# A change to a kernel

A Trainium2 kernel in Tile. Each change is traced through the code before it is run; then its result is given, and at the end why.

## The inputs

From the reference program:

~~~python
D_MODEL = 1024
BATCH = 1
SEQ = 1024
DEPTH = 2
DEC_BATCH = 8
DEC_SEQ = 1
PAST_LEN = 8192
PAGE_SIZE = 128
H_RET = 4
RET_DK = 128
RET_DV = 128
RET_W = H_RET * RET_DV
RET_CHUNK = 128
GM_GROUPS = 4
GM_CH = 128
GM_W = GM_GROUPS * GM_CH
GMLP_CHUNK = 128
MIX_W = RET_W + GM_W
IN_W = 4 * RET_W + 2 * GM_W
D_FF = 2048
CONV_W = 3
ROPE_BASE = 10000.0
EPS = 1e-6
kernel_name = "hybrid_retention_gmlp_convffn_step"
_drawn_inputs = setup_inputs
def setup_inputs(seed: int = 0) -> dict:
    key = jax.random.key(seed)
    ks = jax.random.split(key, 24)
    def nrm(k, shape, s):
        return jax.random.normal(k, shape, jnp.float32) * s
    D = D_MODEL
    return {
        "x_prompt": nrm(ks[0], (BATCH, SEQ, D), 1.0),
        "x_sample": nrm(ks[1], (DEC_BATCH, DEC_SEQ, D), 1.0),
        "state_ret": nrm(ks[2], (DEPTH, DEC_BATCH, H_RET, RET_DK, RET_DV), 0.5),
        "state_conv": nrm(ks[3], (DEPTH, DEC_BATCH, CONV_W - 1, 2 * D_FF), 1.0),
        "c_prompt": nrm(ks[4], (BATCH, D), 1.0),
        "c_sample": nrm(ks[5], (DEC_BATCH, D), 1.0),
        "w_ada": nrm(ks[6], (DEPTH, D, 6 * D), D ** -0.5),
        "b_ada": nrm(ks[7], (DEPTH, 6 * D), 0.01),
        "g_mix": 1.0 + nrm(ks[8], (DEPTH, D), 0.01),
        "w_in": nrm(ks[9], (DEPTH, D, IN_W), D ** -0.5),
        "ret_gn_gain": 1.0 + nrm(ks[10], (DEPTH, RET_W), 0.01),
        "gmlp_ln_gain": 1.0 + nrm(ks[11], (DEPTH, GM_W), 0.01),
        "w_s": nrm(ks[12], (DEPTH, GM_GROUPS, GMLP_CHUNK, GMLP_CHUNK), GMLP_CHUNK ** -0.5),
        "b_s": 1.0 + nrm(ks[13], (DEPTH, GM_GROUPS, GMLP_CHUNK), 0.1),
        "w_out": nrm(ks[14], (DEPTH, MIX_W, D), MIX_W ** -0.5),
        "g_ffn": 1.0 + nrm(ks[15], (DEPTH, D), 0.01),
        "w_up": nrm(ks[16], (DEPTH, D, 2 * D_FF), D ** -0.5),
        "conv_w": nrm(ks[17], (DEPTH, CONV_W, 2 * D_FF), CONV_W ** -0.5),
        "conv_b": nrm(ks[18], (DEPTH, 2 * D_FF), 0.01),
        "w_down": nrm(ks[19], (DEPTH, D_FF, D), D_FF ** -0.5),
        "g_final": 1.0 + nrm(ks[20], (D,), 0.01),
    }
def setup_inputs(seed=0):
    import zlib
    import numpy as np
    out = dict(_drawn_inputs(seed))
    spreads = {}
    factors = {'g_mix': 5.33,
     'ret_gn_gain': 8.0,
     'gmlp_ln_gain': 5.633,
     'g_ffn': 5.493,
     'conv_b': 7.856,
     'g_final': 5.91}
    for name, (base, spread) in spreads.items():
        noise = np.random.default_rng([zlib.crc32(name.encode()), seed]).standard_normal(out[name].shape)
        drawn = base * np.exp(spread * noise) if base else spread * noise
        out[name] = __import__('jax').numpy.asarray(drawn.astype(out[name].dtype))
    for name, factor in factors.items():
        out[name] = (out[name] * factor).astype(out[name].dtype)
    return out
~~~

## The kernel

This version passes the check below. Parts that the changes do not touch are left out, as marked.

~~~python
from contextlib import ExitStack
import concourse.bass as bass
import concourse.tile as tile
from concourse import mybir
from concourse._compat import with_exitstack
F32 = mybir.dt.float32
F32R = mybir.dt.float32r
I32 = mybir.dt.int32
ACTF = mybir.ActivationFunctionType
ALU = mybir.AluOpType
AX = mybir.AxisListType
DEPTH = 2
D = 1024
SEQ = 1024
NB = 8
T = SEQ + NB
CW = 344
NC3 = 3
KT = 8
DFF = 2048
EPS = 1e-6
PAST = 8192
SLOT = T + 2
NSLOT = 23
QW = CW // 4
RS = 64.0 / 9.0
GAMMA = [1.0 - 2.0 ** (-5.0 - h) for h in range(4)]
P_GMIX, P_GFFN, P_GN, P_LN, P_CW, P_CB, P_ADA, P_W00, P_B0, NPAR = 0, 8, 16, 20, 24, 120, 152, 200, 204, 208
OUT_GROUPS = ((0, 1, 4), (5, 2), (3, 6, 7))
DOWN_GROUPS = ((0, 1), (2, 3), (4, 5), (6, 7), (8, 9, 10), (11, 12), (13, 14, 15))
DOWN_AFTER = {2: 0, 4: 1, 6: 2, 8: 3, 11: 4, 15: 5}
GROUPS3 = ((0, 1, 2), (3, 4, 5), (6, 7))
ORDER = (2, 0, 1)
RAW = 2
BUDGET = 2
ADA = (1, 0, 2, 3, 4, 5)
KB = 1.31
class Task:
    def __init__(self, gen, after, prio):
        self.gen, self.after, self.prio = gen, after, prio
        self.ready, self.done = 0, False
class Side:
    def __init__(self):
        self.q, self.now = [], 0
    def add(self, gen, after=(), prio=1):
        t = Task(gen, tuple(after), prio)
        i = 0
        while i < len(self.q) and self.q[i].prio <= prio:
            i += 1
        self.q.insert(i, t)
        return t
# ... lines 52 to 64 left out
    def drain(self, *tasks):
        while not all(t.done for t in tasks):
            self.tick(0.5)
# ... lines 68 to 73 left out
):
    nc = tc.nc
    cp = ctx.enter_context(tc.tile_pool(name="const", bufs=1))
    lp = ctx.enter_context(tc.tile_pool(name="layer", bufs=1))
    tp = ctx.enter_context(tc.tile_pool(name="slots", bufs=NSLOT))
    sp = ctx.enter_context(tc.tile_pool(name="small", bufs=2))
    pb = ctx.enter_context(tc.tile_pool(name="pbank", bufs=8, space=bass.MemoryType.PSUM))
    dp = ctx.enter_context(tc.tile_pool(name="dram", bufs=2, space=bass.MemoryType.DRAM))
    side = Side()
    count = [0]
    def slot(name, dt=F32):
        count[0] += 1
        return tp.tile([128, SLOT], dt, tag="t", name=f"{name}_{count[0]}")
    def bank(name):
        count[0] += 1
        return pb.tile([128, 512], F32, tag="bank", name=f"{name}_{count[0]}")
    def big():
        return bank("big")
    def sps():
        return bank("side")
    def small(shape, name, bufs=2):
        count[0] += 1
        return sp.tile(shape, F32, tag=name, name=f"{name}_{count[0]}", bufs=bufs)
    def v3(t, off=0):
        return t[:, off:off + T].rearrange("p (c n) -> p c n", c=NC3)
    ident = cp.tile([128, 128], F32, name="ident")
    ones_m = cp.tile([128, 32], F32, name="ones_m")
    qms = [cp.tile([128, 8, 32], F32, name=f"qm{i}") for i in range(1)]
    tri = cp.tile([128, 128], F32, name="tri")
    dec = cp.tile([128, 16], F32, name="dec")
    pars = cp.tile([128, DEPTH, NPAR], F32, name="pars")
    gf = cp.tile([128, 8], F32, name="gf")
    X = cp.tile([128, KT, T], F32, name="X")
    XS = cp.tile([128, KT, NB], F32, name="XS")
    ACS = cp.tile([128, KT, NB], F32, name="ACS")
    Hh = cp.tile([128, KT, T + 2], F32R, name="Hh")
    Hl = cp.tile([128, KT, T + 2], F32R, name="Hl")
    Hhf = Hh.bitcast(F32)
    vrows = cp.tile([128, DEPTH, 4, NB], F32, name="vrows")
    craw = slot("craw")[:, 0:256].rearrange("p (k b) -> p k b", k=KT)
    scond = cp.tile([128, KT, 32], F32, name="scond")
    pieces, units = [], []
    for l in range(DEPTH):
        def add(*aps):
            pieces.extend(aps)
            units.append(len(aps))
        def head(h):
            return [w_in[l, m] for m in (8 + h, 4 + h, h, 12 + h)]
        def group(g):
            return [w_in[l, 20 + g], w_in[l, 16 + g]]
        def rows(w, groups):
            o = 0
            for g in groups:
                yield [w[l, o + i] for i in range(len(g))]
                o += len(g)
# ... lines 129 to 147 left out
    def split(t, n):
        hi, lo = slot("hi", F32R), slot("lo", F32R)
        nc.scalar.activation(out=hi[:, 0:n], in_=t[:, 0:n], func=ACTF.Copy)
        nc.vector.tensor_tensor(out=lo[:, 0:n], in0=t[:, 0:n], in1=hi.bitcast(F32)[:, 0:n], op=ALU.subtract)
        return hi, lo
    class Weights:
        def __init__(self):
            self.raw, self.split = {}, {}
            self.issued = self.started = self.done = self.n = self.unit = 0
        def issue(self, upto):
            while self.issued < min(upto, len(pieces)):
                t = slot("raw")
                nc.sync.dma_start(out=t[:, 0:1024], in_=pieces[self.issued])
                self.raw[self.issued] = t
                self.issued += 1
        def high(self):
            i = self.started
            self.issue(i + 1)
            hi = slot("hi", F32R)
            nc.scalar.activation(out=hi[:, 0:1024], in_=self.raw[i][:, 0:1024], func=ACTF.Copy)
            self.split[i] = [hi]
            self.started += 1
            self.issue(self.started + RAW)
        def low(self):
            i = self.done
            lo = slot("lo", F32R)
            nc.vector.tensor_tensor(
                out=lo[:, 0:1024], in0=self.raw.pop(i)[:, 0:1024], in1=self.split[i][0].bitcast(F32)[:, 0:1024],
                op=ALU.subtract)
            self.split[i].append(lo)
            self.done += 1
        def prepare(self):
            if self.started == self.done:
                self.high()
            self.low()
        def ahead(self):
            if self.done < self.started:
                self.low()
            if self.unit < len(units) and self.started < min(self.n + units[self.unit], len(pieces)):
                self.high()
        def get(self, lazy=0):
            k = units[self.unit]
            while self.done < self.n + k - lazy:
                self.prepare()
            r = range(self.n, self.n + k)
            self.n += k
            self.unit += 1
            return r
        def __getitem__(self, i):
            while self.done <= i:
                self.prepare()
            return self.split[i]
        def tile(self, unit, t):
            hi, lo = self[unit[t // 8]]
            c = (t % 8) * 128
            return hi[:, c:c + 128], lo[:, c:c + 128]
    W = Weights()
    def mm3(out, whi, wlo, rhi, rlo, start, stop):
        nc.tensor.matmul(out, whi, rhi, start=start, stop=False)
        nc.tensor.matmul(out, whi, rlo, start=False, stop=False)
        nc.tensor.matmul(out, wlo, rhi, start=False, stop=stop)
    def chunk(c, last=0):
        n = CW + (last if c == NC3 - 1 else 0)
        return n, slice(c * CW, c * CW + n)
    def cols(c):
        return slice(c * CW, (c + 1) * CW)
    def unit(evac, R):
        u = W.get()
        a, b = None, small([128, 1], "wb", 4)
        for c in range(NC3):
            n, s = chunk(c, 2)
            ps = big()
            for k in range(KT):
                hi, lo = W.tile(u, k)
# ... lines 222 to 234 left out
    def joint(evacs, norms, order, ready, R):
        u = W.get()
        ab = [(slot("row"), small([128, 1], "wb", 4)) for _ in evacs]
        for o, c in enumerate(order):
            n, s = chunk(c, 2)
            for i, (a, b) in enumerate(ab):
                ready(c, i)
                ps = big()
                for k in range(KT):
                    hi, lo = W.tile(u, i * 8 + k)
# ... lines 245 to 255 left out
    def partial(acts, gt, first):
        u = W.get(lazy=1)
        K = len(acts)
        for m in range(KT):
            i = 0
            for c in range(NC3):
                ps = big()
                for k, (ah, al) in enumerate(acts):
                    hi, lo = W.tile(u, m * K + k)
# ... lines 265 to 280 left out
    def rsqrt(x, y, t):
        tt, stt = nc.vector.tensor_tensor, nc.vector.scalar_tensor_tensor
        nc.vector.tensor_scalar(
            out=y.bitcast(I32), in0=x.bitcast(I32), scalar1=-0.5, scalar2=float(0x5F1FFFF9),
            op0=ALU.mult, op1=ALU.add)
        tt(out=t, in0=y, in1=y, op=ALU.mult)
        stt(out=t, in0=t, scalar=-0.703952253, in1=x, op0=ALU.mult, op1=ALU.mult)
        stt(out=y, in0=t, scalar=0.703952253 * 2.38924456, in1=y, op0=ALU.add, op1=ALU.mult)
        tt(out=t, in0=y, in1=y, op=ALU.mult)
        tt(out=t, in0=t, in1=x, op=ALU.mult)
        stt(out=t, in0=t, scalar=-10.0 / 3.0, in1=t, op0=ALU.add, op1=ALU.mult)
        stt(out=y, in0=t, scalar=5.0, in1=y, op0=ALU.add, op1=ALU.mult)
    def squares(c, ms, hold, add=True, t=None):
        n = CW if c < 2 else CW - NB
        t = v3(slot("sq")) if t is None else t
        o, x = t[:, 0:len(ms), 0:n], X[:, ms[0]:ms[-1] + 1, c * CW:c * CW + n]
        nc.scalar.activation(out=o, in_=x, func=ACTF.Square)
        hold.append(t)
        if add and len(hold) == 2:
            a, b = hold
            nc.vector.tensor_tensor(out=a[:, :, 0:n], in0=a[:, :, 0:n], in1=b[:, :, 0:n], op=ALU.add)
    def add_squares(c, hold, gate=None):
        n = CW if c < 2 else CW - NB
        a, _, d = hold
        tt = nc.vector.tensor_tensor
        tt(out=a[:, 0:2, 0:n], in0=a[:, 0:2, 0:n], in1=d[:, 0:2, 0:n], op=ALU.add)
        if c == 2:
            if gate is not None:
                g = small([128, KT, NB], "gs")
                tt(out=g, in0=ACS, in1=gate[:, :, 1:9], op=ALU.mult)
                tt(out=XS, in0=XS, in1=g, op=ALU.add)
            q = small([128, KT, NB], "gs")
            nc.scalar.activation(out=q, in_=XS, func=ACTF.Square)
            for j, ms in enumerate(((0, 1, 2), (3, 4, 5), (6, 7))):
                nc.vector.tensor_reduce(
                    out=a[:, j, n:CW], in_=q[:, ms[0]:ms[-1] + 1].rearrange("p m b -> p b m"), axis=AX.X, op=ALU.add)
        return [a[:, 0], a[:, 1], a[:, 2]]
    def inv_rms(rows):
        return root(sums(rows))
    def sums(rows):
        ps = sps()
        for i, a in enumerate(rows):
            for j in range(4):
                nc.tensor.matmul(
                    ps[32 * j:32 * j + 32, 0:QW], ones_m, a[:, j * QW:(j + 1) * QW], start=(i == 0),
                    stop=(i == len(rows) - 1), tile_position=(0, 32 * j))
        return ps
    def root(ps):
        w = small([128, 3, QW], "rw", 1)
        nc.vector.tensor_scalar(
            out=w[:, 0], in0=ps[:, 0:QW], scalar1=EPS * RS, scalar2=None, op0=ALU.add)
        rsqrt(w[:, 0], w[:, 1], w[:, 2])
        return w[:, 1]
    def spread(w, js=range(4)):
        r = sps()
        for j in js:
            nc.tensor.matmul(
                r[:, j * QW:(j + 1) * QW], ident[:, 32 * j:32 * j + 1].to_broadcast([128, 128]), w,
                start=True, stop=True)
        return r
    def to_dram(w):
        rd = dp.tile([4, QW], F32, tag="rd", name=f"rd{count[0]}")
        nc.gpsimd.dma_start(out=rd, in_=w[0:128:32])
        return rd
    def from_dram(o, rd):
        nc.sync.dma_start(out=o, in_=rd.rearrange("j n -> (j n)")[0:o.shape[1]].partition_broadcast(128))
    def columns(B):
        b, t = B[:, :, 0:1].to_broadcast([128, KT, 2]), slice(T, T + 2)
        nc.scalar.activation(out=Hh[:, :, t], in_=b, func=ACTF.Copy)
        nc.vector.tensor_tensor(out=Hl[:, :, t], in0=b, in1=Hhf[:, :, t], op=ALU.subtract)
    def scaled(c, ms, A, late):
        n = CW if c < 2 else CW - NB
        s = slice(c * CW, c * CW + n)
        for m in ms:
            a, x = A[:, m, 0:1], X[:, m, s]
            nc.scalar.activation(out=Hh[:, m, s], in_=x, func=ACTF.Copy, scale=a)
            late.append(lambda x=x, a=a, m=m: nc.vector.scalar_tensor_tensor(
                out=Hl[:, m, s], in0=x, scalar=a, in1=Hhf[:, m, s], op0=ALU.mult, op1=ALU.subtract))
# ... lines 359 to 399 left out
        for ms in GROUPS3:
# ... lines 401 to 421 left out
    def rows_scale():
        R = slot("R")
        nc.gpsimd.memset(R[:, SEQ:T], 1.0)
        return R
    def final_partial(acts, gt, A, B=None, out=None):
        u = W.get(lazy=1)
        K = len(acts)
        norms = []
        R = None
        if out is None:
            R = rows_scale()
            columns(B)
        for o, c in enumerate(ORDER):
# ... lines 435 to 437 left out
            for ms in GROUPS3:
# ... lines 439 to 442 left out
                for i, (m, k) in enumerate(mk):
                    hi, lo = W.tile(u, m * K + k)
# ... lines 445 to 458 left out
                if out is None:
                    scaled(c, ms, A, late)
                squares(c, ms, hold, out is None or o < 2)
                if o == 0 and ms[0] == 0:
                    W[u[-1]]
# ... lines 464 to 478 left out
    class Ada:
        def __init__(self, l, mod):
            self.l, self.mod, self.raw, self.i = l, mod, {}, 0
        def issue(self, upto):
            while self.i < min(upto, 48):
                t = slot("ada")
                nc.sync.dma_start(out=t[:, 0:1024], in_=w_ada[self.l, ADA[self.i // 8], self.i % 8])
                self.raw[self.i] = t
                self.i += 1
        def part(self, p, ahead, by=2):
            mod = self.mod
            first = ADA.index(p) * 8
            self.issue(first + by)
            yield 2 if ahead else 9
            ps = sps()
            for k0 in range(0, KT, by):
                if ahead:
                    self.issue(first + min(k0 + by + ahead, KT))
                for k in range(k0, k0 + by):
                    w = self.raw.pop(first + k)
                    for j in range(4):
                        nc.tensor.matmul(
                            ps[32 * j:32 * j + 32, 0:256], scond[:, k, :], w[:, j * 256:(j + 1) * 256],
                            start=(k == 0), stop=(k == KT - 1), tile_position=(0, 32 * j))
                if not ahead:
                    self.issue(first + min(k0 + 2 * by, KT))
                yield 3 if ahead or k0 + by == KT else 9
            t = small([128, 256], "adat", 1)
            nc.scalar.activation(out=t, in_=ps[:, 0:256], func=ACTF.Copy)
            yield 4.5
            ps = sps()
            for n in range(2):
                nc.tensor.transpose(ps[:, n * 128:(n + 1) * 128], t[:, n * 128:(n + 1) * 128], ident)
            src = ps[:, 0:256].rearrange("p (n j b) -> p j n b", n=2, j=4)[:, :, :, 0:9]
            bias = pars[:, self.l, P_ADA + p * 8:P_ADA + (p + 1) * 8].rearrange("p (j n) -> p j n", n=2)
            nc.vector.tensor_tensor(
                out=mod[p].rearrange("p (j n) b -> p j n b", n=2), in0=src,
                in1=bias.unsqueeze(3).to_broadcast([128, 4, 2, 9]), op=ALU.add)
            if p in (0, 3):
                sh = mod[p]
                nc.vector.tensor_tensor(
                    out=sh[:, :, 1:9], in0=sh[:, :, 1:9], in1=sh[:, :, 0:1].to_broadcast([128, 8, 8]),
                    op=ALU.subtract)
            if p in (1, 4):
                g0 = P_GMIX if p == 1 else P_GFFN
                gb = pars[:, self.l, g0:g0 + 8].unsqueeze(2).to_broadcast([128, 8, 9])
                nc.vector.scalar_tensor_tensor(
                    out=mod[p], in0=mod[p], scalar=1.0, in1=gb, op0=ALU.add, op1=ALU.mult)
    mod = cp.tile([128, 7, 8, 9], F32, name="mod")
    mods = [[mod[:, p if p < 5 else 5 + l] for p in range(6)] for l in range(DEPTH)]
    adas = [Ada(l, mods[l]) for l in range(DEPTH)]
    def col(l, c):
        return pars[:, l, c:c + 1]
    def halves(src, evac):
        pss = [sps(), sps()]
        for q in range(8):
            nc.tensor.transpose(
                pss[q // 4][:, q % 4 * 128:(q % 4 + 1) * 128], src[:, q * 128:(q + 1) * 128], ident)
        for hf, ps in enumerate(pss):
            evac(hf, ps)
# ... lines 539 to 560 left out
    class Head:
        def __init__(self, l, h, R, cos, sin):
            self.l, self.h, self.R, self.cos, self.sin = l, h, R, cos, sin
            self.tasks = []
        def rope_evac(self, ps, name):
            q, b = ps
            sw = slot(name + "s")
            nc.scalar.activation(out=q[:, 0:T], in_=q[:, 0:T], func=ACTF.Identity, bias=b)
            nc.scalar.activation(out=sw[0:64, 0:T], in_=q[64:128, 0:T], func=ACTF.Copy)
            nc.scalar.activation(out=sw[64:128, 0:T], in_=q[0:64, 0:T], func=ACTF.Copy)
            self.sw = sw
            return q
        def rope(self, q, sw):
            nc.vector.tensor_tensor(out=q[:, 0:T], in0=q[:, 0:T], in1=self.cos[:, 0:T], op=ALU.mult)
            nc.vector.tensor_tensor(out=sw[:, 0:T], in0=sw[:, 0:T], in1=self.sin[:, 0:T], op=ALU.mult)
            nc.vector.tensor_tensor(out=q[:, 0:T], in0=q[:, 0:T], in1=sw[:, 0:T], op=ALU.add)
        def evac_v(self, ps):
            self.v, b = ps
            nc.scalar.activation(out=self.v[:, 0:T], in_=self.v[:, 0:T], func=ACTF.Identity, bias=b)
            self.tasks.append(side.add(self.task_v()))
        def evac_k(self, ps):
            self.k = self.rope_evac(ps, "k")
            self.tasks.append(side.add(self.task_k(self.sw), after=self.tasks))
        def evac_q(self, ps):
            self.q = self.rope_evac(ps, "q")
            self.tasks.append(side.add(self.task_q(self.sw), after=self.tasks))
        def evac_g(self, ps):
            self.g, b = ps
            nc.scalar.activation(out=self.g[:, 0:T], in_=self.g[:, 0:T], func=ACTF.Silu, bias=b)
            self.tasks.append(side.add(self.task_o(), after=self.tasks))
        def evacs(self):
            return [self.evac_v, self.evac_k, self.evac_q, self.evac_g]
        def task_v(self):
            self.vt = slot("vt")
            yield 3
            def ev(hf, ps):
                nc.scalar.activation(out=self.vt[:, hf * 512:(hf + 1) * 512], in_=ps, func=ACTF.Copy)
# ... lines 598 to 603 left out
            vd = dp.tile([8, 128], F32, tag="vd", name=f"vd{self.l}{self.h}")
# ... lines 605 to 612 left out
        def task_k(self, sw):
# ... lines 614 to 618 left out
            def ev(hf, ps):
                nc.scalar.activation(
                    out=kt[:, hf * 512:(hf + 1) * 512], in_=ps, func=ACTF.Identity, scale=dec[:, h:h + 1])
# ... lines 622 to 628 left out
            S = self.S[:, 0:1024].rearrange("p (c e) -> p c e", c=8)
# ... lines 630 to 643 left out
            yield 3.5
            nc.gpsimd.dma_start(out=rp_o[self.l, h], in_=S[:, 7])
            s0 = self.S0[:, 0:1024]
            nc.vector.scalar_tensor_tensor(out=s0, in0=s0, scalar=GAMMA[h], in1=vb, op0=ALU.mult, op1=ALU.add)
            yield 2
            nc.gpsimd.dma_start(
                out=rs_o[self.l, h], in_=self.S0[:, 0:1024].rearrange("p (b e) -> p b e", b=8))
        def task_q(self, sw):
            h = self.h
            qm = qms[0]
            yield 2
            self.rope(self.q, sw)
            yield 4
            nc.vector.tensor_copy(qm.rearrange("p b n -> p (b n)")[:, 0:232:33], self.q[:, SEQ:T])
            at = slot("at")
            pss = [sps(), sps()]
            for q in range(8):
                t = slice(q * 128, (q + 1) * 128)
                nc.tensor.matmul(
                    pss[q // 4][:, q % 4 * 128:(q % 4 + 1) * 128], self.k[:, t], self.q[:, t], start=True, stop=True)
            for hf, ps in enumerate(pss):
                nc.vector.scalar_tensor_tensor(
                    out=at[:, hf * 512:(hf + 1) * 512].rearrange("p (c i) -> p c i", c=4),
                    in0=ps.rearrange("p (c i) -> p c i", c=4), scalar=dec[:, 12 + h:13 + h],
                    in1=tri.unsqueeze(1).to_broadcast([128, 4, 128]), op0=ALU.mult, op1=ALU.mult)
            ps = sps()
            for b in range(8):
                j = b // 2
                nc.tensor.matmul(
                    ps[32 * j:32 * j + 32, 0:128], qm[:, b], self.S0[:, b * 128:(b + 1) * 128],
                    start=(b % 2 == 0), stop=(b % 2 == 1), tile_position=(0, 32 * j))
            self.os = small([128, 128], "os")
            nc.scalar.activation(out=self.os, in_=ps[:, 0:128], func=ACTF.Copy)
            yield 3.5
            self.o = slot("o")
            pss = [sps(), sps()]
            for c in range(8):
                t = slice(c * 128, (c + 1) * 128)
                out = pss[c // 4][:, c % 4 * 128:(c % 4 + 1) * 128]
                nc.tensor.matmul(out, at[:, t], self.vt[:, t], start=True, stop=(c == 0))
                if c:
                    nc.tensor.matmul(out, self.q[:, t], self.S[:, (c - 1) * 128:c * 128], start=False, stop=True)
            for hf, ps in enumerate(pss):
                nc.scalar.activation(out=self.o[:, hf * 512:(hf + 1) * 512], in_=ps, func=ACTF.Copy)
            yield 1
            yield 0.3
            yield from row_norm(self.o, self.os, (2, 1), (dec[:, 8 + h:9 + h], dec[:, 4 + h:5 + h]))
            yield 4.5
        def task_o(self):
            l, h = self.l, self.h
            mix = slot("mix")
            gain = col(l, P_GN + h)
            yield 2
            def ev(hf, ps):
                s = slice(hf * 512, (hf + 1) * 512)
                nc.vector.scalar_tensor_tensor(
                    out=mix[:, s], in0=ps, scalar=gain, in1=self.g[:, s], op0=ALU.mult, op1=ALU.mult)
            ps = sps()
            nc.tensor.transpose(ps[:, 0:128], self.os, ident)
            halves(self.o, ev)
            for j in range(4):
                nc.vector.scalar_tensor_tensor(
                    out=mix[:, SEQ + 2 * j:SEQ + 2 * j + 2], in0=ps[:, 34 * j:34 * j + 2], scalar=gain,
                    in1=self.g[:, SEQ + 2 * j:SEQ + 2 * j + 2], op0=ALU.mult, op1=ALU.mult)
            self.mix = split(mix, T)
    class Group:
        def __init__(self, l, g, R, wst, bsb):
            self.l, self.g, self.R, self.wst, self.bsb = l, g, R, wst, bsb
            self.tasks = []
        def evac_vv(self, ps):
            self.vv, b = ps
            nc.scalar.activation(out=self.vv[:, 0:T], in_=self.vv[:, 0:T], func=ACTF.Gelu_apprx_tanh, bias=b)
            self.tasks.append(side.add(self.task_v()))
        def evac_u(self, ps):
            self.u, b = ps
            nc.scalar.activation(out=self.u[:, 0:T], in_=self.u[:, 0:T], func=ACTF.Gelu_apprx_tanh, bias=b)
            self.tasks.append(side.add(self.task_s(), after=self.tasks))
        def evacs(self):
            return [self.evac_vv, self.evac_u]
        def task_v(self):
            l, g = self.l, self.g
            self.vn = slot("vn")
            yield 2.5
            def ev(hf, ps):
                nc.scalar.activation(out=self.vn[:, hf * 512:(hf + 1) * 512], in_=ps, func=ACTF.Copy)
            ps = sps()
            nc.tensor.transpose(ps[:, 0:128], self.vv[:, T - 128:T], ident)
            halves(self.vv, ev)
            vr = small([128, 128], "os")
            nc.scalar.activation(out=vr, in_=ps[:, 0:128], func=ACTF.Copy)
            yield 0.8
            yield from row_norm(self.vn, vr, (1, 4.5))
            yield 5.5
            ps = sps()
            nc.tensor.transpose(ps[:, 0:128], vr, ident)
            self.ss = small([128, 8], "ss")
            vo = vrows[:, l, g]
            nc.vector.tensor_scalar(out=vo, in0=ps[:, 120:128], scalar1=col(l, P_LN + g), scalar2=None, op0=ALU.mult)
            nc.vector.tensor_scalar(
                out=self.ss, in0=vo, scalar1=col(l, P_W00 + g), scalar2=col(l, P_B0 + g),
                op0=ALU.mult, op1=ALU.add)
        def task_s(self):
            l, g = self.l, self.g
            mix = slot("mix")
            yield 1
            pss = [sps(), sps()]
            for q in range(8):
                t = slice(q * 128, (q + 1) * 128)
                nc.tensor.matmul(
                    pss[q // 4][:, q % 4 * 128:(q % 4 + 1) * 128], self.vn[:, t], self.wst[:, g], start=True, stop=True)
            for hf, ps in enumerate(pss):
                s = slice(hf * 512, (hf + 1) * 512)
                nc.vector.scalar_tensor_tensor(
                    out=mix[:, s].rearrange("p (c i) -> p c i", c=4), in0=ps.rearrange("p (c i) -> p c i", c=4),
                    scalar=col(l, P_LN + g), in1=self.bsb[:, g].unsqueeze(1).to_broadcast([128, 4, 128]),
                    op0=ALU.mult, op1=ALU.add)
            yield 2.5
            nc.vector.tensor_tensor(out=mix[:, 0:SEQ], in0=mix[:, 0:SEQ], in1=self.u[:, 0:SEQ], op=ALU.mult)
            nc.vector.tensor_tensor(out=mix[:, SEQ:T], in0=self.ss, in1=self.u[:, SEQ:T], op=ALU.mult)
            self.mix = split(mix, T)
    class Ffn:
        def __init__(self, l, R, cbs, acol):
            self.l, self.R, self.cbs, self.acol = l, R, cbs, acol
            self.f, self.tasks = {}, {}
        def get(self, *ps):
            side.drain(*[self.tasks[p] for p in ps])
            return [tuple(t[:, 0:T] for t in self.f.pop(p)) for p in ps]
        def conv(self, ps, i):
            l = self.l
            w = [col(l, P_CW + 32 * t + i) for t in range(3)]
            c = slot("c")
            nc.gpsimd.memset(c[:, T:SLOT], 0.0)
            a, b = ps
            nc.scalar.activation(out=a[:, 0:T], in_=a[:, 0:T], func=ACTF.Identity, bias=b)
            nc.scalar.activation(
                out=c[:, 0:T], in_=a[:, 0:T], func=ACTF.Identity, scale=w[2], bias=col(l, P_CB + i))
            nc.scalar.activation(out=self.acol[:, i], in_=a[:, SEQ - 2:T], func=ACTF.Copy)
            return a, c
        def taps(self, ac, i):
            a, c = ac
            w = [col(self.l, P_CW + 32 * t + i) for t in range(3)]
            for off, wt in ((1, w[1]), (2, w[0])):
                nc.vector.scalar_tensor_tensor(
                    out=c[:, off:off + T], in0=a[:, 0:T], scalar=wt, in1=c[:, off:off + T],
                    op0=ALU.mult, op1=ALU.add)
                yield 1.5
            nc.vector.scalar_tensor_tensor(
                out=c[:, SEQ:T], in0=a[:, SEQ:T], scalar=w[2], in1=self.cbs[:, i], op0=ALU.mult, op1=ALU.add)
            return c
        def evac_a(self, ps, p):
            ac = self.conv(ps, p)
            def rest():
                yield 3
                self.c1 = yield from self.taps(ac, p)
                nc.scalar.activation(out=self.c1[:, 0:T], in_=self.c1[:, 0:T], func=ACTF.Silu)
            self.first = side.add(rest())
        def evac_b(self, ps, p):
            ac = self.conv(ps, 16 + p)
            def rest():
                yield 3.5
                c1, c2 = self.c1, (yield from self.taps(ac, 16 + p))
                yield 2.5
                nc.vector.tensor_tensor(out=c2[:, 0:T], in0=c2[:, 0:T], in1=c1[:, 0:T], op=ALU.mult)
                hi, lo = slot("ahi", F32R), slot("alo", F32R)
                nc.scalar.activation(out=hi[:, 0:T], in_=c2[:, 0:T], func=ACTF.Copy)
                yield 2.5
                nc.vector.tensor_tensor(
                    out=lo[:, 0:T], in0=c2[:, 0:T], in1=hi.bitcast(F32)[:, 0:T], op=ALU.subtract)
                self.f[p] = (hi, lo)
            self.tasks[p] = side.add(rest(), after=[self.first])
        def evacs(self, p):
            return [lambda ps: self.evac_a(ps, p), lambda ps: self.evac_b(ps, p)]
    with tc.manual_schedule():
        nc.sync.dma_start(out=craw, in_=cT)
        nc.gpsimd.dma_start(out=ident, in_=ident_d)
        nc.gpsimd.dma_start(out=pars, in_=par.rearrange("l p n -> p l n"))
        nc.gpsimd.dma_start(out=tri, in_=cmask)
        nc.gpsimd.dma_start(out=dec, in_=cdec)
        for t in qms:
            nc.gpsimd.memset(t, 0.0)
        nc.gpsimd.dma_start(out=gf, in_=gfin)
        nc.gpsimd.dma_start(out=XS, in_=xT[:, :, SEQ:T])
        nc.vector.memset(ones_m, RS / D)
        nc.scalar.activation(out=scond, in_=craw, func=ACTF.Silu)
        def load_x(c, ms=slice(0, KT)):
            s = slice(c * CW, (c + 1) * CW)
            nc.sync.dma_start(out=X[:, ms, s], in_=xT[:, ms, s])
        A, B = mods[0][1], mods[0][0]
        for ms in GROUPS3:
            load_x(0, slice(ms[0], ms[-1] + 1))
        W.issue(2)
        halves_t = [slot("ada") for _ in range(KT)]
        for h in range(2):
            for k, t in enumerate(halves_t):
                hs = slice(h * 512, (h + 1) * 512)
                nc.sync.dma_start(out=t[:, hs], in_=w_ada[0, 1, k][:, hs])
        adas[0].i = KT
        R = rows_scale()
        holds = [[], [], []]
        for ms in GROUPS3:
            squares(0, ms, holds[0])
        def norm0():
            rows = add_squares(0, holds[0])
            yield
            ps = sums(rows)
            yield
            w = root(ps)
            yield
            r = spread(w)
            yield
            nc.scalar.activation(out=R[:, 0:CW], in_=r[:, 0:CW], func=ACTF.Copy)
        ns = [norm0()] + [norm(c, holds[c], R, A, B, dma=False) for c in (1, 2)]
        def operands(c):
            for ms in GROUPS3:
                late = []
                scaled(c, ms, A, late)
                for f in late:
                    f()
        def chunk_squares(c):
            for ms in GROUPS3:
                squares(c, ms, holds[c])
        def steps(g, n=1):
            for _ in range(n):
                next(g, None)
        wm = slot("wm", F32R)
        nc.vector.tensor_copy(wm[:, 0:512], ones_m[:, 0:1].to_broadcast([128, 512]))
        wps = sps()
        def warm(n):
            for _ in range(n):
                nc.tensor.matmul(wps, wm[:, 0:128], wm[:, 0:512], start=True, stop=True)
        def piece(ps, h, k):
            for j in range(4):
                nc.tensor.matmul(
                    ps[32 * j:32 * j + 32, 0:128], scond[:, k, :],
                    halves_t[k][:, h * 512 + j * 128:h * 512 + (j + 1) * 128], start=(k == 0), stop=(k == KT - 1),
                    tile_position=(0, 32 * j))
        def half_out(ps):
            t = small([128, 256], "adat", 1)[:, 0:128]
            nc.scalar.activation(out=t, in_=ps[:, 0:128], func=ACTF.Copy)
            return t
        def half_scale(h, t):
            ms = range(4 * h, 4 * h + 4)
            hs = slice(4 * h, 4 * h + 4)
            ps = sps()
            nc.tensor.transpose(ps[:, 0:128], t, ident)
            b0 = P_ADA + KT + 4 * h
            nc.vector.tensor_tensor(
                out=A[:, hs], in0=ps[:, 0:128].rearrange("p (j b) -> p j b", j=4)[:, :, 0:9],
                in1=pars[:, 0, b0:b0 + 4].unsqueeze(2).to_broadcast([128, 4, 9]), op=ALU.add)
            nc.vector.scalar_tensor_tensor(
                out=A[:, hs], in0=A[:, hs], scalar=1.0,
                in1=pars[:, 0, P_GMIX + 4 * h:P_GMIX + 4 * h + 4].unsqueeze(2).to_broadcast([128, 4, 9]),
                op0=ALU.add, op1=ALU.mult)
            for m in ms:
                late = []
                scaled(0, [m], A, late)
                late[0]()
        warm(42)
        W.prepare()
        W.prepare()
        steps(ns[0])
        ph = [sps(), sps()]
        for k in range(KT):
            piece(ph[0], 0, k)
            warm(1)
        load_x(1)
        load_x(2)
        W.issue(3)
        adas[0].issue(16)
        shift = adas[0].part(0, 8)
        u = list(W.get())
        ab = [(slot("row"), small([128, 1], "wb", 4)) for _ in range(2)]
        t = half_out(ph[0])
        piece(ph[1], 1, 0)
        half_scale(0, t)
        piece(ph[1], 1, 1)
        piece(ph[1], 1, 2)
        pu = [big(), big()]
        def first0(i, k):
            hi, lo = W.tile(u, i * 8 + k)
            mm3(pu[i][:, 0:CW], hi, lo, Hh[:, k, 0:CW], Hl[:, k, 0:CW], k == 0, k == KT - 1)
        for k in range(4):
            first0(0, k)
            piece(ph[1], 1, 3 + k)
            if k == 1:
                steps(ns[0])
        first0(1, 0)
        piece(ph[1], 1, 7)
        t = half_out(ph[1])
        first0(1, 1)
        half_scale(1, t)
        first0(1, 2)
        first0(1, 3)
        operands(1)
        chunk_squares(2)
        steps(ns[2])
        W.prepare()
        u += list(W.get())
        for i in range(2):
            for k in range(4, KT):
                first0(i, k)
            nc.scalar.activation(out=ab[i][0][:, 0:CW], in_=pu[i][:, 0:CW], func=ACTF.Copy)
        def first(c, i, between=None):
            n, s = chunk(c, 2)
            ps = big()
            a, b = ab[i]
            for k in range(KT):
                if between is not None:
                    between(k)
                hi, lo = W.tile(u, i * 8 + k)
                mm3(ps[:, 0:n], hi, lo, Hh[:, k, s], Hl[:, k, s], k == 0, k == KT - 1)
            nc.scalar.activation(out=a[:, cols(c)], in_=ps[:, 0:CW], func=ACTF.Copy)
            if c == NC3 - 1:
                nc.scalar.activation(out=b, in_=ps[:, CW:CW + 1], func=ACTF.Copy)
        operands(2)
        first(1, 0)
        first(1, 1)
        steps(ns[2])
        ab.append((slot("row"), small([128, 1], "wb", 4)))
        first(0, 2)
        steps(shift, 5)
        steps(ns[2])
        steps(ns[0])
        def meanwhile(k):
            if k == 3:
                steps(shift, 2)
                steps(ns[2])
                columns(B)
                chunk_squares(1)
                steps(ns[1])
        first(1, 2, meanwhile)
        steps(ns[0])
        W.high()
        first(2, 0)
        steps(ns[0])
        steps(ns[1])
        W.low()
        first(2, 1)
        steps(ns[1], 2)
        def scaled_rows(i):
            a, _ = ab[i]
            nc.vector.tensor_tensor(out=a[:, 0:T], in0=a[:, 0:T], in1=R[:, 0:T], op=ALU.mult)
            return ab[i]
        for l in range(DEPTH):
            mod = mods[l]
            gt1, gt2 = mod[2], mod[5]
            cos, sin = slot("cos"), slot("sin")
            nc.sync.dma_start(out=cos[:, 0:T], in_=rope[0])
            nc.sync.dma_start(out=sin[:, 0:T], in_=rope[1])
            wst = lp.tile([128, 4, 128], F32, tag="la", name=f"wst{l}")
            bsb = lp.tile([128, 4, 128], F32, tag="lb", name=f"bsb{l}")
            nc.sync.dma_start(out=wst, in_=wsT[l])
            nc.sync.dma_start(out=bsb, in_=bs[l].partition_broadcast(128))
            heads = [Head(l, h, R, cos, sin) for h in range(4)]
            grps = [Group(l, g, R, wst, bsb) for g in range(4)]
            def run_units(ev):
                for e in ev:
                    unit(e, R)
            def mixes(ks):
                objs = [(heads + grps)[k] for k in ks]
                side.drain(*[o.tasks[-1] for o in objs])
                return [tuple(t[:, 0:T] for t in o.mix) for o in objs]
            ev = heads[0].evacs()
            if l == 0:
                ev[0](scaled_rows(0))
                ev[1](scaled_rows(1))
                first(2, 2, lambda k: side.tick(KB / 3))
                ev[2](scaled_rows(2))
                del ev[:3]
            else:
                joint(ev[:2], norms, ORDER, lambda c, i: side.drain(norms[0]), R)
                del ev[:2]
            nc.gpsimd.affine_select(
                out=wst, in_=wst, pattern=[[0, 4], [1, 128]], channel_multiplier=-1, base=0,
                compare_op=ALU.is_ge, fill=0.0)
            ada_t = {}
            if l == 0:
                for p in range(2, 6):
                    ada_t[p] = side.add(adas[0].part(p, 2), after=list(ada_t.values())[-1:], prio=2)
            run_units(ev)
            run_units(heads[1].evacs())
            run_units(grps[0].evacs())
            run_units(grps[1].evacs())
            if l == 0:
                side.drain(ada_t[2])
            partial(mixes(OUT_GROUPS[0]), gt1, True)
            for h in (2, 3):
                run_units(heads[h].evacs())
            for g in (2, 3):
                run_units(grps[g].evacs())
            partial(mixes(OUT_GROUPS[1]), gt1, False)
            a = mixes(OUT_GROUPS[2])
            if l == 0:
                side.drain(*ada_t.values())
            sc = slot("sconv")
            scv = sc[:, 0:512].rearrange("p (r i b) -> p r i b", r=2, b=8)
            nc.gpsimd.dma_start(out=scv, in_=s_conv[l])
            nc.gpsimd.dma_start(out=ncs0_o[l], in_=s_conv[l, :, 1])
            cbs = lp.tile([128, 32, 8], F32, tag="la", name=f"cbs{l}")
            acol = lp.tile([128, 32, 10], F32, tag="lb", name=f"acol{l}")
            def bc(c0):
                return pars[:, l, c0:c0 + 32].unsqueeze(2).to_broadcast([128, 32, 8])
            nc.gpsimd.tensor_tensor(out=cbs, in0=scv[:, 0], in1=bc(P_CW), op=ALU.mult)
            nc.gpsimd.tensor_tensor(out=scv[:, 1], in0=scv[:, 1], in1=bc(P_CW + 32), op=ALU.mult)
            nc.gpsimd.tensor_tensor(out=cbs, in0=cbs, in1=scv[:, 1], op=ALU.add)
            nc.gpsimd.tensor_tensor(out=cbs, in0=cbs, in1=bc(P_CB), op=ALU.add)
            R, norms = final_partial(a, gt1, mod[4], mod[3])
            ffn = Ffn(l, R, cbs, acol)
            nxt = None
            for p in range(16):
                if p == 0:
                    joint(ffn.evacs(0), norms, ORDER, lambda c, i: side.drain(norms[0]), R)
                    if l + 1 < DEPTH:
                        for q in ADA:
                            nxt = side.add(adas[l + 1].part(q, 0, 4), after=[nxt] if nxt else [], prio=2)
                else:
                    run_units(ffn.evacs(p))
                if p in DOWN_AFTER:
                    partial(ffn.get(*DOWN_GROUPS[DOWN_AFTER[p]]), gt2, p == 2)
            if nxt:
                side.drain(nxt)
            nc.gpsimd.dma_start(out=acol_o[l], in_=acol)
            fs = ffn.get(*DOWN_GROUPS[-1])
            if l + 1 < DEPTH:
                R, norms = final_partial(fs, gt2, mods[l + 1][1], mods[l + 1][0])
            else:
                _, norms = final_partial(fs, gt2, gf, out=yT)
        nc.gpsimd.dma_start(out=vr_o, in_=vrows)
        side.drain(*norms)
def kernel(**inputs):
    import numpy as np
    import concourse.bacc as _bacc
    import concourse.tile as _tile
    from concourse import mybir as _mybir
    from concourse.bass_utils import run_bass_kernel_spmd as _run
    a = {k: np.asarray(v) for k, v in inputs.items()}
    f32 = np.float32
    L = DEPTH
    def feat(x):
        return np.moveaxis(x.reshape(x.shape[:-1] + (-1, 128)), -1, -2)
    x_all = np.concatenate([a["x_prompt"][0], a["x_sample"][:, 0]], 0)
    xT = x_all.T.reshape(8, 128, T).transpose(1, 0, 2)
    c_all = np.concatenate([a["c_prompt"], a["c_sample"], np.zeros((23, D), f32)], 0)
    cT = c_all.T.reshape(8, 128, 32).transpose(1, 0, 2)
    def cols(w):
        m = w.shape[2] // 128
        return w.reshape(L, 8, 128, m, 128).transpose(0, 3, 2, 1, 4).reshape(L, m, 128, 1024)
    def rows(w, groups):
        t = w.reshape(L, -1, 128, 8, 128)
        o = np.concatenate([t[:, list(g)].transpose(0, 3, 1, 2, 4).reshape(L, -1, 128, 128) for g in groups], 1)
        return o.reshape(L, -1, 8, 128, 128).transpose(0, 1, 3, 2, 4).reshape(L, -1, 128, 1024)
    w_ada = a["w_ada"].reshape(L, 8, 128, 6, 1024).transpose(0, 3, 1, 2, 4)
    s_ret = a["state_ret"].transpose(0, 2, 3, 1, 4)
    s_conv = a["state_conv"].reshape(L, NB, 2, 32, 128).transpose(0, 4, 2, 3, 1)
    wsT = a["w_s"].transpose(0, 3, 1, 2)
    par = np.concatenate([
        feat(a["g_mix"]), feat(a["g_ffn"]), feat(a["ret_gn_gain"]), feat(a["gmlp_ln_gain"]),
        feat(a["conv_w"]).transpose(0, 2, 1, 3).reshape(L, 128, 96), feat(a["conv_b"]), feat(a["b_ada"]),
        np.repeat(a["w_s"][:, None, :, 0, 0], 128, 1), np.repeat(a["b_s"][:, None, :, 0], 128, 1),
    ], 2)
    arg = (f32(-np.log(10000.0)) * np.arange(64, dtype=f32) / f32(64)).astype(f32)
    freq = np.exp(arg.astype(np.float64)).astype(f32)
    pos = np.concatenate([np.arange(SEQ), np.full(NB, PAST)]).astype(f32)
    ang = (pos[None, :] * freq[:, None]).astype(f32)
    cos, sin = np.cos(ang.astype(np.float64)).astype(f32), np.sin(ang.astype(np.float64)).astype(f32)
    rope = np.stack([np.concatenate([cos, cos], 0), np.concatenate([-sin, sin], 0)])
    i = np.arange(128, dtype=np.float64)
    g = np.array(GAMMA, np.float64)
    s = 128.0 ** -0.5
    cmask = i[:, None] <= i[None, :]
    qd = g[None, :] ** (i[:, None] + 1.0)
    cdec = np.concatenate([
        s * g[None, :] ** (127.0 - i[:, None]), qd, RS * qd * qd, s * g[None, :] ** -(i[:, None] + 1.0)], 1)
    ident = np.eye(128)
    ins = {
        "xT": xT, "cT": cT, "w_in": cols(a["w_in"]), "w_out": rows(a["w_out"], OUT_GROUPS), "w_up": cols(a["w_up"]),
        "w_down": rows(a["w_down"], DOWN_GROUPS), "w_ada": w_ada, "s_ret": s_ret, "s_conv": s_conv, "wsT": wsT,
        "bs": a["b_s"], "par": par, "gfin": feat(a["g_final"]),
        "rope": rope.astype(f32), "cmask": cmask.astype(f32), "cdec": cdec.astype(f32), "ident": ident.astype(f32),
    }
    outs = {
        "yT": (128, 8, T), "acol": (L, 128, 32, 10), "ncs0": (L, 128, 32, NB), "rp": (L, 4, 128, 128),
        "rs": (L, 4, 128, NB, 128), "vr": (128, L, 4, NB),
    }
    nc = _bacc.Bacc("TRN2", target_bir_lowering=False, num_devices=1)
    arrays, args = {}, []
    for name, v in ins.items():
        v = np.ascontiguousarray(v)
        arrays[f"in_{name}"] = v
        args.append(nc.dram_tensor(f"in_{name}", v.shape, _mybir.dt.from_np(v.dtype), kind="ExternalInput").ap())
    for name, shape in outs.items():
        args.append(nc.dram_tensor(f"out_{name}", shape, F32, kind="ExternalOutput").ap())
# ... lines 1136 to 1152 left out
~~~

## The check

Each version is built for the chip and then run in the instruction-level simulator with its race detector on. The run must end, and the outputs must be finite and agree with the reference within bounds. A version can fail by a data race, a semaphore race, a deadlock, NaN or inf, wrong values, a read of memory that it has not written, or a refusal by the build. The simulator fills memory that was never written with NaN and refuses most reads of bytes that still belong to an earlier tile. Tile gives a tile its slot at its first write; tiles of one tag take their slots in the order in which the code first writes them, while other ready work may be reordered; a deadlock over slots is found when the kernel is built.

## Change 1, to the kernel above

~~~diff
--- before.py
+++ after.py
@@ -841,7 +841,7 @@
         R = rows_scale()
         holds = [[], [], []]
         for ms in GROUPS3:
-            squares(0, ms, holds[0])
+            squares(0, ms, holds[0], t=X[:, ms[0]:ms[-1] + 1, CW:2 * CW])
         def norm0():
             rows = add_squares(0, holds[0])
             yield
@@ -906,11 +906,6 @@
         for k in range(KT):
             piece(ph[0], 0, k)
             warm(1)
-        load_x(1)
-        load_x(2)
-        W.issue(3)
-        adas[0].issue(16)
-        shift = adas[0].part(0, 8)
         u = list(W.get())
         ab = [(slot("row"), small([128, 1], "wb", 4)) for _ in range(2)]
         t = half_out(ph[0])
@@ -927,6 +922,11 @@
             piece(ph[1], 1, 3 + k)
             if k == 1:
                 steps(ns[0])
+                load_x(1)
+                load_x(2)
+                W.issue(3)
+                adas[0].issue(16)
+                shift = adas[0].part(0, 8)
         first0(1, 0)
         piece(ph[1], 1, 7)
         t = half_out(ph[1])
~~~

### Trace

1. The diff, in order.
   - Hunk 1: the three chunk-0 square calls get `t=X[:, ms[0]:ms[-1] + 1, CW:2 * CW]`, so they write X columns 344..687 and take no slot of tag "t".
   - Hunk 2: `load_x(1)`, `load_x(2)`, `W.issue(3)`, `adas[0].issue(16)` and `shift = ...` leave their place before `u = list(W.get())`.
   - Hunk 3: the same five lines land in the `first0(0, k)` loop under `if k == 1`, after `steps(ns[0])`. They touch X columns 344..1031, sync-queue DMAs and eight "ada" slots.

2. Shapes of the new scratch. For c = 0, n = 344. The groups give X[:, 0:3], X[:, 3:6] and X[:, 6:8], so t is [128,3,344] twice and [128,2,344] once. `o = t[:, 0:len(ms), 0:n]` fits each exactly. Input is columns 0..343 and output 344..687, so no element is both. X is F32, as the former slot was; ScalarE may read and write SBUF.

3. Does any later user need more rows than the last piece has? The call with `len(hold) == 2` adds X[:, 3:6] into X[:, 0:3]. The third call makes the length 3 and adds nothing. `add_squares` then uses `a[:, 0:2, 0:n]` and `d[:, 0:2, 0:n]`; d has two rows. The row sums are m = 0+3+6, 1+4+7 and 2+5, all eight squares.

4. Who reads the scratch last? `rows` is `[a[:, 0], a[:, 1], a[:, 2]]`, and `sums` reads `a[:, j * QW:(j + 1) * QW]` with QW = 86, so j = 3 ends at 344. norm0 runs to its first yield at `steps(ns[0])` after the two prepares, which traces `add_squares`. The second step, at k == 1, traces `ps = sums(rows)`. Nothing after that yield uses rows: `root(ps)` and `spread(w)` work on PSUM and a small tile.

5. Could the load overwrite squares before TensorE reads them? `load_x(1)` now stands after `steps(ns[0])` in the same `if`, thus after the twelve matmuls in program order. Both sides name tile X, so Tile records the write-after-read and makes the DMA wait for the matmuls' completion. The DVE adds and ScalarE writes on those bytes are covered by the same access history. In the old position this load would have come before `sums`; the move is what closes it.

6. Does anything read chunk 1 or 2 of X before the moved loads? The lines crossed include `W.get`, `half_out`, `piece`, `half_scale`, `first0` and `steps(ns[0])`, whose read of the scratch is step 5's matter. `half_scale` calls `scaled(0, [m], A, late)`, columns 0..343 only; `first0` reads Hh and Hl columns 0..343. The first reader of chunk 1's data is `operands(1)`, of chunk 2's `chunk_squares(2)`, both after the loop. `ns[1]` and `ns[2]` are advanced only later; norm's body is left out.

7. `W.issue(3)`: the first `prepare` calls `high`, which ends with `issue(1 + RAW)` = 3; the second ends with `issue(4)`. Four pieces are already issued, so the call does nothing in either place. Crossing `W.get` alters nothing.

8. `shift`: bound once, at k == 1, in the enclosing function. Its uses, `steps(shift, 5)` and the one in `meanwhile`, are later. `part(0, 8)` has first = 8; `adas[0].i = KT` is set earlier, so `issue(16)` loads entries 8..15, as `part` pops.

9. Slots at the new `issue(16)`: R, hi/lo of two pieces (4), raw2 and raw3 (2), eight halves: 15. Eight more make 23 = NSLOT. wm is free after its last `warm(1)` in the preceding loop, and craw after scond. The row tiles of `ab` get their slot at the later evacuation. The old code also had the first square slot live here. Demand therefore falls by one.

10. Can the sync queue now block something its own wait needs? `load_x(1)` waits for `sums`. That needs chunk 0 of X, ones_m and preceding TensorE work: halves, scond and split pieces 0 and 1, all issued on queues before it. `first0(0, 0)` and `first0(0, 1)` need A from the first half only. No dependency leads back to the moved DMAs, so the wait ends. Later hi, lo and square slots come after the halves are freed by `piece(ph[1], 1, 7)`.

11. PSUM: no bank request is added or moved; ph, pu and the `sums` bank are asked for in the same order.

12. Weighing: the riskiest new access is the chunk-1 DMA over the squares, closed by `steps(ns[0])` standing just before `load_x(1)` with Tile's tracking of X. Left-out parts of norm and the unit lists are unaffected by the printed edits. The forecast is a pass.

Verdict before the run: it passes the check (chance of passing: 91 in 100).

### Result

The version passed the check.

## Why change 1 passed

A near version produced NaN or inf:

~~~text
NonfiniteError: rw_58_538 has 4928 nan elements, 44.76744186046512%
~~~

From that version to this one:

~~~diff
--- before.py
+++ after.py
@@ -899,5 +899,5 @@
                 scaled(0, [m], A, late)
                 late[0]()
-        warm(4)
+        warm(42)
         W.prepare()
         W.prepare()
@@ -907,9 +907,4 @@
             piece(ph[0], 0, k)
             warm(1)
-        load_x(1)
-        load_x(2)
-        W.issue(3)
-        adas[0].issue(16)
-        shift = adas[0].part(0, 8)
         u = list(W.get())
         ab = [(slot("row"), small([128, 1], "wb", 4)) for _ in range(2)]
@@ -928,4 +923,9 @@
             if k == 1:
                 steps(ns[0])
+                load_x(1)
+                load_x(2)
+                W.issue(3)
+                adas[0].issue(16)
+                shift = adas[0].part(0, 8)
         first0(1, 0)
         piece(ph[1], 1, 7)
~~~

The change parks the chunk-0 squares in X columns 344..687, the home of chunk 1. It could most easily break if chunk 1 were loaded before those squares were consumed. `add_squares` returns `a[:, 0]`, `a[:, 1]`, `a[:, 2]`, which are rows of X, and TensorE reads them only in `ps = sums(rows)`, traced by `steps(ns[0])` at `k == 1`. `load_x(1)` now stands after that call, so Tile makes the DMA wait for those reads.

The near version kept `load_x(1)` ahead of `u = list(W.get())`, still before that step. It also had `warm(4)` for `warm(42)`, but those matmuls write only `wps`, which nothing reads, so that line cannot make the NaN. Program order then put the load between `add_squares` and `sums`, and Tile kept that order faithfully: no race, but `sums` added raw signed x in place of squares. A negative total reached `rsqrt`. The message fits: 44.767% of 128 × 86 = 11008 elements is 4928, and 4928 / 32 = 154, so 154 of 344 tokens, each repeated on 32 partitions. The message names an `rw` tile, which `root` allocates; that it is norm0's is likely.

The rule is from the code and Tile's access tracking: dependencies follow the order in which accesses are written.

On a chip. No chip run of this version is shown, and a pass in the simulator leaves that open.

The trace in hindsight. The forecast was right. Step 5 decided it, and also named the near version's fault: "this load would have come before `sums`". Step 9 is false in "eight halves: 15": at the new `issue(16)`, `piece(ph[1], 1, 0)` to piece 4 already stand before it, so three halves are still to be read, 10 slots, and 18 with the eight loads. "Demand therefore falls by one" is false with it: counted in the same way, the old place held 16 slots, with all eight halves and the first square, and 24 with the loads, so demand falls by six. Its conclusion that there is room holds. The result bears out the conclusions of steps 9 and 10: the build found no slot deadlock in this version, and the run ended. Step 6 leaves the body of norm unseen, but its generators are not advanced before the moved loads.

To carry over. When a tensor's not-yet-loaded region is borrowed as scratch, find the last read of the scratch in traced order, generators included, and check that the load is traced after it; Tile orders accesses as written and cannot tell which order was meant.
